# A change to a kernel

A Trainium2 kernel in raw Bass. Each change is traced through the code before it is run; then its result is given, and at the end why.

## The inputs

From the reference program:

~~~python
D_MODEL = 1024
BATCH = 1
SEQ = 256
DEPTH = 2
A_HEADS = 4
A_KEY_DIM = 128
A_VAL_DIM = 128
A_KEY_WIDTH = A_HEADS * A_KEY_DIM
A_WIDTH = A_HEADS * A_VAL_DIM
HGRN_CHUNK = 64
B_WIDTH = D_MODEL - A_WIDTH
B_BLOCKS = 8
B_BLOCK_DIM = B_WIDTH // B_BLOCKS
B_CONV = 4
RG_C = 8.0
C_HEADS = 16
C_HEAD_DIM = D_MODEL // C_HEADS
Q_BLOCK = 128
D_FF = 2816
FFN_CONV = 3
EPS = 1e-6
N_EVEN = (DEPTH + 1) // 2
N_ODD = DEPTH // 2
EVEN_SIZES = (A_KEY_WIDTH, A_KEY_WIDTH, A_WIDTH, A_WIDTH, B_WIDTH, B_WIDTH)
EVEN_IN = sum(EVEN_SIZES)
ODD_SIZES = (D_MODEL, D_MODEL, D_MODEL, C_HEADS)
ODD_IN = sum(ODD_SIZES)
N_MIXERS = 2
N_EVEN_2 = (DEPTH + 1) // 2
N_ODD_2 = DEPTH // 2
MLA_HEADS = 16
QK_NOPE = 64
QK_ROPE = 32
V_DIM = 64
Q_LORA = 384
KV_LORA = 256
MLA_IN = Q_LORA + KV_LORA + QK_ROPE
ROPE_THETA = 10000.0
NEG_INF = -1e30
S5_GROUP = 16
S5_GROUPS = D_MODEL // S5_GROUP
S5_STATE = 64
DT_MIN = 0.001
DT_MAX = 0.1
N_EXPERTS = 8
TOP_K = 2
D_FF_EXPERT = 3584
def setup_inputs(seed=0):
    out = dict(first_inputs(seed))
    for name, value in second_inputs(seed + 1).items():
        if name != "x":
            out[name + "_2"] = value
    return out
def setup_inputs(seed=0):
    import zlib
    import numpy as np
    out = dict(_drawn_inputs(seed))
    spreads = {}
    factors = {'hgrn_lb_logits': 4.924,
     'rg_ba': 8.0,
     'rg_bx': 8.0,
     'ffn_conv_b': 3.364,
     'mix_norm_2': 2.893,
     'mla_q_norm_2': 8.0,
     'mla_kv_norm_2': 5.224,
     's5_lambda_re_2': 64.0,
     's5_lambda_im_2': 26.824,
     's5_log_dt_2': 39.2,
     's5_b_re_2': 59.384,
     's5_b_im_2': 50.248,
     's5_c_re_2': 29.936,
     's5_c_im_2': 51.24,
     'ffn_norm_2': 3.825}
    for name, (base, spread) in spreads.items():
        noise = np.random.default_rng([zlib.crc32(name.encode()), seed]).standard_normal(out[name].shape)
        drawn = base * np.exp(spread * noise) if base else spread * noise
        out[name] = __import__('jax').numpy.asarray(drawn.astype(out[name].dtype))
    for name, factor in factors.items():
        out[name] = (out[name] * factor).astype(out[name].dtype)
    return out
~~~

## The kernel

This version passes the check below. Parts that the changes do not touch are left out, as marked.

~~~python
from contextlib import ExitStack
import numpy as np
import concourse.bass as bass
from concourse import mybir
P = 128
T = 256
D = 1024
KD = D // P
HEADS = 16
HD = D // HEADS
ROPE = 32
EPS = 1e-6
NEG = -1e30
A_HEADS = 4
CHUNK = 64
# ... lines 16 to 19 left out
FF_TILES = FF // P
EXPERTS = 8
FE = 3584
FE_TILES = FE // P
Q_LORA, KV_LORA = 384, 256
S5_TILES = 32
PAIRS = T // 2
SLOTS = 4
SLOT = 6144
# ... lines 29 to 38 stand in the diff
CAP = 88
FT_UNIT = 2
STRIP = 64
F32 = mybir.dt.float32
# ... lines 43 to 52 left out
LINEAR = {
# ... lines 54 to 58 left out
def phase_units(name):
    if name in LINEAR:
        tiles, k = LINEAR[name]
        per = UNIT_TILES if k == KD else tiles
        return [min(per, tiles - t) * k * P for t in range(0, tiles, per)]
# ... lines 64 to 81 left out
FFN = {"ffn0": FF_TILES, "ffn1": FF_TILES, "ffn2": FF_TILES, "moe": EXPERTS * FE_TILES}
FT0, _t = {}, 0
for _name, _c in FFN.items():
    FT0[_name] = _t
    _t += _c
NORMS = [("n1", 8), ("n2", 8), ("n3", 8), ("n4", 8), ("n5", 8), ("n6", 8), ("n7", 8),
# ... lines 88 to 130 left out
    def wait(self, n=None):
        self.eng.wait_ge(self.sem, self.n if n is None else n)
def build_program(nc, a):
    ctx = ExitStack()
    with ctx:
# ... lines 136 to 141 left out
        hT = sb("hT", [P, KD, T])
# ... lines 143 to 163 left out
        rows_in = nc.dram_tensor("rows_in", (EXPERTS * T, D), F32, kind="Internal").ap()
        rows_out = nc.dram_tensor("rows_out", ((EXPERTS + 2) * CAP, D), F32, kind="Internal").ap()
# ... lines 166 to 170 left out
        before = cst[:, CST["before"]:CST["before"] + P]
        pair_row = cst[:, CST["pair"]:CST["pair"] + PAIRS]
# ... lines 173 to 175 left out
        def part(start, tiles=1):
            return scr[:, start * T:(start + tiles) * T]
        ps = ctx.enter_context(nc.psum_tensor("ps", [P, 8, 512], F32))
        def acc(i):
            return ps[:, i // 2, (i % 2) * T:(i % 2) * T + T]
# ... lines 181 to 188 left out
        def sum_of(name):
            return ps[:, 4, 0:T] if name in ("n3", "n7") else acc(0)
# ... lines 191 to 194 left out
        def tokens(n):
            return tok[:, n // 2, n % 2 * 512:n % 2 * 512 + 512]
        def y_sum(d):
            return ps[:, d // 5, d % 5 * CAP:d % 5 * CAP + CAP]
# ... lines 199 to 205 stand in the diff
        lead_act, lead_dve = sem("lead_act"), sem("lead_dve")
        s5_loaded = sem("s5_loaded")
        slot_loaded = [sem(f"slot_loaded{i}") for i in range(SLOTS)]
        slot_free = sem("slot_free")
# ... lines 210 to 222 left out
        up_ready = sem("up_ready")
        gate_init = sem("gate_init")
        gate_conv = sem("gate_conv")
        gate_act = sem("gate_act")
        val_init = sem("val_init")
        conv_step = sem("conv_step")
        hid_ready = sem("hid_ready")
# ... lines 230 to 238 left out
        at = {n: sem("at_" + n) for n in (
# ... lines 240 to 246 left out
        fin = {n: sem("fin_" + n) for n in ("tokens", "root", "row", "rowtaken", "ytaken", "yeready")}
        out_taken = sem("out_taken")
        combined, first_copied = sem("combined"), sem("first_copied")
        moe_loaded = [sem(f"moe_loaded{i}") for i in range(RING)]
        moe_free = sem("moe_free")
        mo = {n: sem("mo_" + n) for n in (
            "sel", "pos", "posm", "flag", "hturned", "htaken", "pick", "gathered", "xready", "place",
            "yetaken", "yturned", "yeready", "spread", "weighted", "pturned", "rows",
            "scattered", "loaded", "ystored", "returned")}
# ... lines 256 to 265 left out
        gbuf, vbuf, hid = ([part(4 * k + i) for i in range(4)] for k in range(3))
        gnorm, vnorm = ([part(24 + 2 * k + i) for i in range(2)] for k in range(2))
        UNITS = FF_TILES // FT_UNIT
        x_half = [[hT[:, 4 * i:4 * i + 4, g * P:(g + 1) * P] for i in range(2)] for g in range(2)]
# ... lines 270 to 342 left out
        ups, downs = [x[:, 0:UP] for x in places], [x[:, UP:UP + DOWN] for x in places]
        hrow = proj[:, 8:16].rearrange("p a n -> p (a n)").rearrange("p (g d) -> p g d", g=2)
        xl = proj[0:CAP, 16:20].rearrange("p a n -> p (a n)")
# ... lines 346 to 353 left out
        def _(sp):
# ... lines 355 to 358 left out
            first = UNIT_TILES // 2 * KD * P
            sp.wait_ge(slot_free, 1)
            sp.dma_start(slots[0][:, 0:first], a["w_even_in"][0, :, 0:first]).then_inc(first_loaded, 16)
            sp.dma_start(slots[0][:, first:], a["w_even_in"][0, :, first:]).then_inc(slot_loaded[0], 16)
            for name in STREAM:
# ... lines 364 to 370 left out
                if fours:
                    with sp.Fori(0, fours) as i:
# ... lines 373 to 388 left out
            def load_tile(h, unit):
                sp.dma_start(places[h], a["w_moe"][bass.ds(unit, 1), :, :].rearrange(
                                 "o p n -> p (o n)")).then_inc(moe_loaded[h], 16)
            for h in range(RING):
                sp.wait_ge(slot_free, left(tile_slots[h]))
                load_tile(h, h)
            with sp.Fori(1, ROUNDS) as i:
                for h in range(RING):
                    sp.wait_ge(moe_free, i * RING + h + 1)
                    load_tile(h, i * RING + h)
# ... lines 399 to 404 left out
        def _(pool):
# ... lines 406 to 410 left out
            for e in range(EXPERTS):
                pool.dma_start(rows_in[e * T:e * T + CAP, :], no_rows).then_inc(mo["scattered"], 16)
            for e in range(EXPERTS - 1, EXPERTS + 2):
                pool.dma_start(rows_out[e * CAP:(e + 1) * CAP, :], no_rows
# ... lines 415 to 420 left out
            for b in (0, 2):
                pool.tensor_copy(mask3[:, b * P:(b + 1) * P], mask).then_inc(at["maskmade"], 1)
            pool.memset(mask3[:, P:2 * P], 0.0).then_inc(at["maskmade"], 1)
            def load(e):
                if e > 2:
                    pool.wait_ge(mo["loaded"], 16 * (e - 2))
                pool.dma_start(xl, rows_in[e * T:e * T + CAP, :]).then_inc(mo["loaded"], 16)
            pool.wait_ge(mo["scattered"], ZEROED)
            pool.wait_ge(mo["rows"], 3)
            for n in range(4):
                pool.indirect_dma_start(
                    out=rows_in, out_offset=bass.IndirectOffsetOnAxis(ap=slot_row[:, n:n + 1], axis=0),
                    in_=hrow[:, n // 2], in_offset=None).then_inc(mo["scattered"], 16)
            pool.wait_ge(mo["scattered"], ZEROED + 16 * 4)
            load(2)
            for e in range(EXPERTS - 1):
# ... lines 437 to 442 stand in the diff
            for n in range(4):
                pool.indirect_dma_start(
                    out=returned[n], out_offset=None, in_=rows_out,
# ... lines 446 to 449 left out
        def _(act):
            own = Order(act, act_own)
            def squares(name, src, ready, first, at_=0):
                for c in range(dict(NORMS)[name]):
                    act.wait_ge(ready, first + c + 1)
                    act.activation(sq[:, at_ + c], src[:, c], ACT.Square).then_inc(sq_ready, 1)
            def root(name):
# ... lines 457 to 460 left out
                act.activation(rms[:, :], sum_of(name), ACT.Sqrt, bias=EPS,
                               scale=1.0 / (P * dict(NORMS)[name])).then_inc(rms_ready, 1)
# ... lines 463 to 465 left out
            def late_norm(name, gain, i0, table=None):
                for c in range(KD):
                    act.wait_ge(x_ready, (X_VERSION[name] - 1) * KD + c + 1)
                    act.activation(hT[:, c], xT[:, c], ACT.Copy, scale=v(gain, i0 + c)
# ... lines 470 to 489 left out
            def post_ffn_norm(no, name):
                for i in range(KD):
                    act.wait_ge(acc_ready, no * KD + i // 2 * 2 + 2)
                    act.activation(sq[:, i], acc(i), ACT.Square).then_inc(sq_ready, 1)
                root(name)
            def hgrn_rglru():
# ... lines 496 to 516 left out
                act.activation(en, bc, ACT.Exp, scale=-1.0).then_inc(hg["exps"], 1)
# ... lines 518 to 551 left out
                for b in range(2):
                    act.wait_ge(hg["total"], b + 1)
                    act.activation(rr[:, b * 512:(b + 1) * 512], ps[:, 4 + b, :], ACT.Sqrt, bias=EPS,
                                   scale=1.0 / P).then_inc(hg["root"], 1)
# ... lines 556 to 618 left out
            def feed_forward(phase, conv):
                layer = {"ffn0": 0, "ffn1": 1}.get(phase, 0)
                def hidden(j, f, i):
                    n = f + FT0[phase]
                    if phase == "moe":
                        act.wait_ge(up_ready, 2 * n + 1)
                        act.activation(gbuf[j % 4], pair(j, 0), ACT.Silu).then_inc(gate_act, 1)
                        return
                    act.wait_ge(up_scaled, 2 * n + 1)
                    if not conv:
                        act.activation(gbuf[j % 4], gnorm[j % 2], ACT.Silu).then_inc(gate_act, 1)
# ... lines 630 to 641 left out
                    act.activation(vbuf[j % 4], vnorm[j % 2], ACT.Identity, bias=bias_v,
                                   scale=tap_v).then_inc(val_init, 1)
# ... lines 644 to 651 left out
            def dense_seven(phase, conv):
                layer = {"ffn0": 0, "ffn1": 1}.get(phase, 0)
                def start(src, dst, half, u, done):
                    for j in range(2):
                        f = 2 * u + j
                        act.activation(dst[:, j], src[:, j], ACT.Identity,
                                       bias=v("ffn_conv_b", (layer * 2 + half) * FF_TILES + f),
                                       scale=v("ffn_conv_w", ((layer * 3 + 2) * 2 + half) * FF_TILES + f)
                                       ).then_inc(done, 1)
                for u in range(UNITS):
                    for k in range(2):
# ... lines 663 to 673 left out
                        elif k == 0:
                            act.wait_ge(up_scaled, SCALED0[phase] + 2 * u + 1)
                            act.activation(acted2[u % 2], scaled2[0], ACT.Silu).then_inc(gate_act, 2)
# ... lines 677 to 717 left out
            def s5_mixer():
                pre_norm("m2")
                def steps(q):
                    if q:
                        act.wait_ge(s5["phase"], q)
                    for j in range(4):
                        act.activation(sv[:, j], pair_row, ACT.Copy,
                                       scale=s5p[:, PHI2, 4 * q + j:4 * q + j + 1]
                                       ).then_inc(s5["steps"], 1)
                def sincos(q):
                    act.wait_ge(s5["phase"], q + 1)
                    act.activation(ss[q % 2], sv, ACT.Sin, scale=TWO_PI_SAFE
# ... lines 730 to 732 left out
                    act.activation(scs[q % 2], scs[q % 2], ACT.Sin, scale=-TWO_PI_SAFE,
# ... lines 734 to 760 left out
                for q in range(KD):
                    act.wait_ge(s5["ysum"], q + 1)
                    act.activation(whole(hT[:, q]), split(sq[:, q]), ACT.Gelu_apprx_tanh
# ... lines 764 to 769 left out
            def take_tokens(half):
                act.wait_ge(mo["hturned"], half + 1)
                for g in range(2):
# ... lines 773 to 775 left out
                    if half == 0:
                        own.wait()
                        own.mark(act.activation(col[:, 26 + g:27 + g], col[:, 24 + g:25 + g], ACT.Copy,
                                                bias=EPS, scale=1.0 / D))
                    own.wait()
                if half:
                    for g in range(2):
                        act.activation(col[:, g:g + 1], col[:, 24 + g:25 + g], ACT.Sqrt,
                                       bias=col[:, 26 + g:27 + g], scale=1.0 / D).then_inc(rt["root"], 1)
                for g in range(2):
# ... lines 786 to 796 stand in the diff
                with act.If(act.value_load(crowded[0:1, 0:1], min_val=0, max_val=1) == 1):
                    for b in range(4):
                        act.wait_ge(rt["spread"], b + 1)
                        act.activation(mixT[:, 2 * b:2 * b + 2].rearrange("p a n -> p (a n)"),
                                       ps[:, b, :], ACT.Copy).then_inc(rt["taken"], 1)
                    for b in range(4):
                        act.wait_ge(rt["hturned"], b + 1)
                        for c in (2 * b, 2 * b + 1):
                            act.activation(hT[:, c], ps[:, 4 + b, c % 2 * T:c % 2 * T + T], ACT.Copy,
                                           scale=v("ffn_norm", 8 + c)).then_inc(rt["taken"], 1)
                    feed_forward("moe", False)
                    act.activation(stat[:, 0, 0:1], ones[:, 0:1], ACT.Sqrt)
                with act.Else():
                    experts_gathered()
                    act.activation(stat[:, 0, 0:1], ones[:, 0:1], ACT.Sqrt)
                    act.wait_ge(moe_free, RING + EXPERTS * FE_TILES)
                    act.activation(ysum[:, 5:8], ps[:, 1, 0:3 * CAP].rearrange("p (a n) -> p a n", a=3),
                                   ACT.Copy).then_inc(fin["ytaken"], 1)
                    act.wait_ge(mo["yturned"], 2 * EXPERTS)
                    act.wait_ge(mo["ystored"], 16 * (EXPERTS - 1))
                    act.activation(ye[:, 512:1024], ps[0:CAP, 3, :], ACT.Copy
                                   ).then_inc(fin["yeready"], 1)
            def router():
# ... lines 820 to 824 left out
                for b in range(2):
                    act.wait_ge(fin["row"], b + 1)
                    act.activation(gain_row[:, b * 512:(b + 1) * 512], ps[:, 6 + b, :], ACT.Copy
                                   ).then_inc(fin["rowtaken"], 1)
            def final_norm():
                for g in range(2):
                    for half in range(2):
                        n = 2 * g + half
                        act.wait_ge(fin["tokens"], n + 1)
# ... lines 834 to 837 left out
                        if half == 0:
                            own.mark(act.activation(col[:, 28 + g:29 + g], col[:, 24 + n:25 + n],
                                                    ACT.Copy, bias=EPS, scale=1.0 / D))
                    own.wait()
                    act.activation(col[:, 4 + g:5 + g], col[:, 25 + 2 * g:26 + 2 * g], ACT.Sqrt,
                                   bias=col[:, 28 + g:29 + g], scale=1.0 / D).then_inc(fin["root"], 1)
            act.wait_ge(cleared, 1)
            own.mark(act.activation(stat[:, 0, 0:1], ones[:, 0:1], ACT.Sqrt))
            for g in range(2):
# ... lines 847 to 850 left out
                act.activation(col[:, g:g + 1], col[:, 24 + g:25 + g], ACT.Sqrt, bias=EPS,
                               scale=1.0 / D).then_inc(lead_act, 1)
# ... lines 853 to 858 left out
            own.mark(act.activation(tiny[:, SPE, 0:4], tiny[:, SPA, 0:4], ACT.Exp, scale=-1.0))
# ... lines 860 to 882 left out
        def _(pe):
# ... lines 884 to 887 left out
            def total(name, at_=0):
                tiles = dict(NORMS)[name]
# ... lines 890 to 917 left out
            def linear(phase, src, ready, first, some=None, ring=WORK, bank0=4):
                tiles, k = LINEAR[phase]
                per = UNIT_TILES if k == KD else tiles
                for i in some or range(tiles):
# ... lines 922 to 926 left out
                    for c in range(k):
                        if i == 0:
                            pe.wait_ge(ready, first + c + 1)
# ... lines 930 to 933 left out
                    if i % per == per - 1 or i == tiles - 1:
                        pe.wait_ge(tile_ready, n + 1)
                        pe.sem_inc(slot_free, 1)
# ... lines 937 to 947 left out
            def feed_forward(phase):
                n_ft = FFN[phase]
                def up(f, i):
                    u, half = f // FT_UNIT, f % FT_UNIT
                    n = UNIT0[phase] + u
                    w = slots[n % SLOTS]
                    if half == 0:
                        pe.wait_ge(slot_loaded[n % SLOTS], LOADED[n] + i * 16)
                    for k in range(2):
                        for c in range(KD):
                            o = ((k * FT_UNIT + half) * KD + c) * P
                            m = pe.matmul(pair(f, k), w[:, o:o + P], hT[:, c], start=c == 0,
                                          stop=c == KD - 1, skip_group_check=True)
                        m.then_inc(up_ready, 1)
                def down(f, i, first=False, last=False):
                    u, half = f // FT_UNIT, f % FT_UNIT
                    w = slots[(UNIT0[phase] + u) % SLOTS]
                    pe.wait_ge(hid_ready, i * 8 + (FT0[phase] + f + 1))
                    for d in range(KD):
                        o = (2 * FT_UNIT * KD + half * KD + d) * P
                        m = pe.matmul(acc(d), w[:, o:o + P], hid[f % 4], start=first and d % 2 == 0,
                                      stop=last, skip_group_check=True)
                        if last:
                            m.then_inc(acc_ready, 1)
                    if half == FT_UNIT - 1 and not last:
                        m.then_inc(slot_free, 1)
# ... lines 974 to 997 left out
                pe.sem_inc(slot_free, 1)
            def dense_seven(phase):
# ... lines 1000 to 1007 left out
                def summed(u, k):
                    t1, t2, t3, t4 = w_sums(phase, u, k)
                    s1, s2, s3, s4 = x_sum
                    def inputs(n):
# ... lines 1012 to 1023 left out
                def up(u, k):
                    pe.wait_ge(up_scaled, SCALED0[phase] + 2 * (u - 1) + k + 1)
                    plain(u, k)
                    summed(u, k)
                def down(u, half):
                    w = slots[(UNIT0[phase] + u) % SLOTS]
                    pe.wait_ge(hid_ready, HID0[phase] + 2 * u + 2)
                    last = u == UNITS - 1 and half == 1
                    for d in range(KD):
                        o = (2 * FT_UNIT * KD + half * KD + d) * P
                        m = pe.matmul(acc(d), w[:, o:o + P], hid2[u % 2][:, half],
                                      start=u == half == 0 and d % 2 == 0, stop=last,
                                      skip_group_check=True)
                        if last:
                            m.then_inc(acc_ready, 1)
                    if half and not last:
                        m.then_inc(slot_free, 1)
# ... lines 1041 to 1068 left out
                pe.sem_inc(slot_free, 1)
            def hgrn_rglru():
                tiles = LINEAR["even_in"][0]
                def project(i):
# ... lines 1073 to 1086 left out
                    if i % UNIT_TILES == UNIT_TILES - 1 or i == tiles - 1:
                        pe.wait_ge(tile_ready, i + 1)
                        pe.sem_inc(slot_free, 1)
# ... lines 1090 to 1180 left out
            def attention(kind, products):
# ... lines 1182 to 1196 left out
                def turn(h):
                    pe.wait_ge(at["prob"], n0 + h + 1)
                    if h >= 2:
                        pe.wait_ge(at[("eventaken", "oddtaken")[h % 2]], p0 + h // 2)
                    for b in range(3):
                        m = pe.transpose(ps[:, 2 + h % 2, b * P:(b + 1) * P],
                                         pbuf[h % 4][:, b * P:(b + 1) * P], ident)
                    m.then_inc(at["pturned"], 1)
# ... lines 1205 to 1236 left out
            def values(phase, src, k, n0):
                units = len(phase_units(phase))
                for half in range(2):
# ... lines 1240 to 1248 left out
                    if units == 2 or half == 1:
                        pe.wait_ge(at["vtile"], n0 + 2 * half + 2)
                        pe.sem_inc(slot_free, 1)
# ... lines 1252 to 1312 left out
            def s5_mixer():
# ... lines 1314 to 1316 left out
                def inputs(q):
# ... lines 1318 to 1347 left out
                def glu(i, chunks):
# ... lines 1349 to 1360 left out
                    if chunks[-1] == KD - 1:
                        m.then_inc(tile_ready, 1)
                        if i % UNIT_TILES == UNIT_TILES - 1 or i == 2 * KD - 1:
                            pe.wait_ge(tile_ready, n + 1)
                            pe.sem_inc(slot_free, 1)
# ... lines 1366 to 1397 left out
                for q in range(KD):
                    if q + 1 < KD:
                        projected((q + 1,))
                        inputs(q + 1)
# ... lines 1402 to 1428 left out
            def router():
# ... lines 1430 to 1440 left out
                for c in range(KD):
# ... lines 1442 to 1444 left out
                    if c % 4 == 3:
                        m.then_inc(fin["row"], 1)
            def experts_dense():
                pe.sem_inc(mo["gathered"], 2 * EXPERTS)
                pe.wait_ge(rt["comb"], 2)
                pe.wait_ge(fin["rowtaken"], 2)
                for e in range(EXPERTS):
                    for g in range(2):
                        m = pe.matmul(acc(e)[:, g * P:(g + 1) * P],
# ... lines 1454 to 1464 left out
                    if c % 2:
                        m.then_inc(rt["hturned"], 1)
                pe.wait_ge(rt["taken"], 4 + KD)
# ... lines 1468 to 1495 stand in the diff
                for c in range(KD):
                    for g in range(2):
                        m = pe.transpose(out_chunk(g, c), xT[:, c, g * P:(g + 1) * P], ident)
                    if c % 4 == 3:
                        m.then_inc(out_turned, 1)
            def experts_gathered():
                def gather(e):
                    pe.wait_ge(mo["pick"], 2 * e + 2)
                    for b in range(2):
                        for k in range(4):
                            c = 4 * b + k
                            for g in range(2):
                                for s in range(0, P, STRIP):
                                    m = pe.matmul(ps[s:s + STRIP, 2 * e + b, k * CAP:(k + 1) * CAP],
                                                  vtok[:, g, c * P + s:c * P + s + STRIP],
                                                  first_picks[e][:, g], start=g == 0, stop=g == 1,
                                                  skip_group_check=True)
                        m.then_inc(mo["gathered"], 1)
                def turn_rows(loads):
                    pe.wait_ge(mo["loaded"], loads)
                    for b in range(2):
                        for k in range(4):
                            for s in range(0, P, STRIP):
                                o = (4 * b + k) * P + s
                                m = pe.matmul(ps[s:s + STRIP, 2 + b, k * CAP:(k + 1) * CAP],
                                              xl[:, o:o + STRIP], ident[0:CAP, 0:CAP],
                                              start=True, stop=True, skip_group_check=True)
                        m.then_inc(mo["gathered"], 1)
                def turn_sums(copies, bank0=6):
                    pe.wait_ge(mo["yetaken"], copies)
                    for d in range(KD):
                        m = pe.transpose(ps[0:CAP, bank0 + d // 4, d % 4 * P:d % 4 * P + P],
# ... lines 1528 to 1530 left out
                def turn_place():
                    pe.wait_ge(mo["weighted"], 2)
                    for g in range(2):
                        m = pe.transpose(ps[0:CAP, 2, g * P:(g + 1) * P], weighted[:, g], ident)
                    m.then_inc(mo["pturned"], 1)
# ... lines 1536 to 1539 left out
                def up(j, loads, inputs=None):
                    pe.wait_ge(moe_loaded[j], loads)
                    for k in range(2):
                        for c in range(KD):
                            if inputs is not None and k == 0 and c % 4 == 0:
                                pe.wait_ge(mo["xready"], inputs + c // 4)
                            for s in range(0, P, STRIP):
                                o = (k * KD + c) * P + s
                                m = pe.matmul(gate_up(j, k)[s:s + STRIP],
                                              ups[j][:, o:o + STRIP], xg[:, c], start=c == 0,
                                              stop=c == KD - 1, skip_group_check=True)
                        m.then_inc(up_ready, 1)
                def down(j, hids):
                    pe.wait_ge(hid_ready, hids)
                    for d in range(KD):
                        for s in range(0, P, STRIP):
                            o = d * P + s
                            m = pe.matmul(y_sum(d)[s:s + STRIP], downs[j][:, o:o + STRIP],
# ... lines 1558 to 1571 stand in the diff
                        pe.wait_ge(mo["yetaken"], copies)
# ... lines 1573 to 1611 stand in the diff
                pe.wait_ge(mo["yeready"], 2 * EXPERTS - 1)
                pe.wait_ge(fin["yeready"], 1)
                for n in range(4):
                    spread(n, 4 + n)
            def experts():
                pe.sem_inc(moe_free, RING)
# ... lines 1618 to 1624 left out
            pe.sem_inc(slot_free, SLOTS)
# ... lines 1626 to 1631 left out
            for c in range(KD):
                if c == KD // 2:
                    pe.wait_ge(lead_dve, 3)
                for g in range(2):
                    m = pe.transpose(acc(c)[:, g * P:(g + 1) * P], vtok[:, g, c * P:(c + 1) * P], ident)
# ... lines 1637 to 1661 left out
        def _(dve):
# ... lines 1663 to 1670 left out
            def gain_tile(name, c, gain, i0, dst=hT):
# ... lines 1672 to 1704 left out
            def hgrn_rglru():
# ... lines 1706 to 1752 left out
                for c in (1, 2):
                    dve.wait_ge(hg["upd"], c + 1)
                    dve.wait_ge(hg["state"], 4 * c - 3)
                    for h in range(A_HEADS):
                        n, last = c * 512 + h * P, h * T + c * CHUNK + CHUNK - 1
# ... lines 1758 to 1859 left out
            def feed_forward(phase, conv):
# ... lines 1861 to 1877 left out
                def hidden(j, f, cb):
# ... lines 1879 to 1890 left out
                    elif cb is not None:
                        dve.wait_ge(up_ready, 2 * n + 2)
                        dve.tensor_tensor(u, pair(j, 1), cb, ALU.mult).then_inc(conv_step, 1)
                        dve.wait_ge(conv_step, n - FT0["moe"] + (3 * FT0["ffn2"] + 1))
# ... lines 1895 to 1898 left out
                    dve.tensor_tensor(hid[j % 4], g, u, ALU.mult).then_inc(hid_ready, 1)
# ... lines 1900 to 1942 left out
            def dense_seven(phase, conv):
# ... lines 1944 to 1961 left out
                def convolve(u, half, src, dst):
                    count, first = 3 * HID0[phase] + 6 * u, half * 2 + 1
# ... lines 1964 to 1970 left out
                    for j in range(2):
                        dve.wait_ge(conv_step, count + first + j)
# ... lines 1973 to 1979 left out
                for u in range(UNITS):
# ... lines 1981 to 1993 left out
                    dve.tensor_tensor(hid2[u % 2], acted2[u % 2], vals2 if conv else scaled2[1], ALU.mult
                                      ).then_inc(hid_ready, 2)
                    dve.wait_ge(hid_ready, HID0[phase] + 2 * u + 2)
# ... lines 1997 to 2061 left out
            def s5_output_step(r):
                tiles = [[x[:, k].rearrange("p q n -> p (q n)").rearrange("p (t c) -> p t c", c=32)
# ... lines 2064 to 2103 left out
            def add_accumulated(no):
                for c in range(KD):
                    dve.wait_ge(acc_ready, no * KD + c // 2 * 2 + 2)
                    dve.tensor_tensor(xT[:, c], xT[:, c], acc(c), ALU.add).then_inc(x_ready, 1)
# ... lines 2108 to 2235 left out
            def slot_rows():
# ... lines 2237 to 2243 left out
                for at_, rows in ((0, T), (4, CAP)):
                    own.mark(dve.scalar_tensor_tensor(
                        out=where[:, 5, at_:at_ + 4].rearrange("p (g k) -> p g k", g=2),
                        in0=tiny[:, IX0:IX0 + 2, 0:2], scalar=float(rows),
# ... lines 2248 to 2250 left out
                dve.tensor_copy(idx[:, 0, :], where[:, 5, :]).then_inc(mo["rows"], 1)
            def picks(e):
                count = cst[:, CST["time"] + T // 2:CST["time"] + T // 2 + CAP]
# ... lines 2254 to 2256 left out
            def final_norm():
                for g in range(2):
                    dve.wait_ge(fin["root"], g + 1)
# ... lines 2260 to 2265 left out
            def experts_gathered():
                count = cst[:, CST["time"] + T // 2:CST["time"] + T // 2 + CAP]
                def take_input(e):
                    for b in range(2):
                        dve.wait_ge(mo["gathered"], 2 * e + b + 1)
                        dve.tensor_tensor(
                            xg[:, 4 * b:4 * b + 4],
                            ps[:, (2 if e else 0) + b, 0:4 * CAP].rearrange("p (c n) -> p c n", c=4),
                            v("ffn_norm", 8 + 4 * b, 4).rearrange("p (c o) -> p c o", o=1
                                                                  ).to_broadcast([P, 4, CAP]),
                            ALU.mult).then_inc(mo["xready"], 1)
                def weights(e):
                    for g in range(2):
                        dve.tensor_scalar(weighted[:, g], count, posm[:, g, e:e + 1],
                                          tiny[:, CB0 + g, e:e + 1], ALU.is_equal, ALU.mult
                                          ).then_inc(mo["weighted"], 1)
# ... lines 2282 to 2288 stand in the diff
                    for d, n in ((0, 5), (5, 3))[0:1 if e == EXPERTS - 1 else 2]:
                        dve.tensor_copy(ysum[:, d:d + n], ps[:, d // 5, 0:n * CAP].rearrange(
                            "p (a n) -> p a n", a=n)).then_inc(mo["yetaken"], 1)
                def take_turned(e):
                    if e:
                        dve.wait_ge(mo["ystored"], 16 * e)
                    for b in range(1 if e == EXPERTS - 1 else 2):
                        dve.wait_ge(mo["yturned"], 2 * e + b + 1)
                        dve.tensor_copy(ye[:, b * 512:(b + 1) * 512],
                                        ps[0:CAP, (2 if e == EXPERTS - 1 else 6) + b, :]
# ... lines 2299 to 2304 left out
                    step(dve.scalar_tensor_tensor(
                        out=tok[:, g], in0=returned[n], scalar=tiny[:, (GB, GA)[k], g:g + 1],
                        in1=tok[:, g] if k else vtok[:, g], op0=ALU.mult, op1=ALU.add))
                take_input(0)
# ... lines 2309 to 2324 stand in the diff
                            take_turned(e - 1)
                        if e == EXPERTS - 2 and f == WEIGHTED_AT:
                            weights(e + 1)
                        if e == EXPERTS - 1 and f == 1:
                            dve.wait_ge(mo["pturned"], 1)
                            dve.tensor_copy(place, ps[0:CAP, 2, 0:T]).then_inc(mo["place"], 1)
# ... lines 2331 to 2336 left out
                for n in range(4):
                    add(n, 4 + n).then_inc(fin["tokens"], 1)
            def experts():
                with dve.If(dve.value_load(crowded[0:1, 0:1], min_val=0, max_val=1) == 1):
                    dve.sem_inc(mo["rows"], 2)
                    dve.sem_inc(mo["yeready"], 2 * EXPERTS)
                    dve.sem_inc(dve_own, 4)
# ... lines 2344 to 2347 left out
                    feed_forward("moe", False)
                    add_accumulated(3)
                    dve.wait_ge(out_turned, 2)
                    for n in range(4):
                        dve.tensor_copy(tokens(n), ps[:, 2 * (n % 2) + n // 2, :]
                                        ).then_inc(fin["tokens"], 1)
# ... lines 2354 to 2362 left out
            for c in range(KD):
                dve.wait_ge(x_turned, c // 2 * 2 + 2)
                dve.tensor_scalar(hT[:, c], acc(c), v("norm_gains", c), None, ALU.mult
# ... lines 2366 to 2389 left out
            for c in range(KD):
                dve.wait_ge(x_turned, KD + c // 2 * 2 + 2)
                dve.tensor_copy(xT[:, c], acc(c)).then_inc(x_ready, 1)
# ... lines 2393 to 2422 left out
    out, at = np.zeros((len(sizes), P, max(sizes)), w.dtype), 0
# ... lines 2424 to 2436 left out
def layouts(i):
# ... lines 2438 to 2443 left out
    odd = i["odd_w_in"][0]
# ... lines 2445 to 2448 left out
    for l in range(2):
        up = i["ffn_w_up"][l]
# ... lines 2451 to 2531 left out
~~~

## The check

Each version is built for the chip and then run in the instruction-level simulator with its race detector on. The run must end, and the outputs must be finite and agree with the reference within bounds. A version can fail by a data race, a semaphore race, a deadlock, NaN or inf, wrong values, a read of memory that it has not written, or a refusal by the build. The simulator fills memory that was never written with NaN and refuses most reads of bytes that still belong to an earlier tile.

## Change 1, to the kernel above

~~~diff
--- before.py
+++ after.py
@@ -29,10 +29,9 @@
 UNIT_TILES = 6
 WORK = 4
 UP, DOWN = 2 * D, D
-RING = 8
-GROUP = 4
-ROUNDS = EXPERTS * FE_TILES // RING
-TURNS = 2 * FE_TILES // RING
+RING = 7
+TURNS = FE_TILES // RING
+ROUNDS = EXPERTS * TURNS
 WEIGHTED_AT = 16
 RETURN_AT = 16
 ZEROED = 16 * (EXPERTS + 3)
@@ -199,7 +198,9 @@
         def pair(f, k):
             return ps[:, 4 + f % 2 * 2 + k, 0:T]
         def gate_up(f, k):
-            return ps[:, 4 + f % 2, k * CAP:(k + 1) * CAP]
+            if f % RING == RING - 1:
+                return ps[:, 2 + k, 4 * CAP:5 * CAP]
+            return ps[:, 4 + f % RING % 2, k * CAP:(k + 1) * CAP]
         small_loaded, late_loaded = sem("small_loaded"), sem("late_loaded")
         x_loaded = [sem(f"x_loaded{g}") for g in range(2)]
         first_loaded = sem("first_loaded")
@@ -437,6 +438,9 @@
                 if e + 3 < EXPERTS:
                     pool.wait_ge(mo["gathered"], 2 * (e + 3))
                     load(e + 3)
+                if e == EXPERTS - 2:
+                    pool.wait_ge(mo["loaded"], 16 * (EXPERTS - 2))
+                    pool.sem_inc(mo["loaded"], 16)
                 pool.wait_ge(mo["yeready"], 2 * e + 2)
                 pool.dma_start(rows_out[e * CAP:(e + 1) * CAP, :], ye).then_inc(mo["ystored"], 16)
             pool.wait_ge(mo["ystored"], 16 * (EXPERTS - 1))
@@ -786,11 +790,11 @@
                     act.activation(vtok[:, g, half * 512:half * 512 + 512], ps[:, g, :], ACT.Copy
                                    ).then_inc(mo["htaken"], 1)
             def experts_gathered():
-                with act.Fori(0, EXPERTS * FE_TILES // 4) as i:
-                    for j in range(4):
-                        n = i * 4 + (FT0["moe"] + j)
+                with act.Fori(0, ROUNDS) as i:
+                    for j in range(RING):
+                        n = i * RING + (FT0["moe"] + j)
                         act.wait_ge(up_ready, 2 * n + 2)
-                        act.activation(gbuf[j][:, 0:CAP], gate_up(j, 0), ACT.Silu
+                        act.activation(gbuf[j % 4][:, 0:CAP], gate_up(j, 0), ACT.Silu
                                        ).then_inc(gate_act, 1)
             def experts():
                 act.wait_ge(mo["flag"], 1)
@@ -1468,28 +1472,26 @@
                 for b in range(4):
                     pe.matmul(ps[:, b, 0:1], ident, mask[:, 0:1], start=True, stop=False,
                               skip_group_check=True)
-                with pe.Fori(0, EXPERTS // 2) as p:
-                    def up(n):
-                        f = n % FE_TILES
-                        pe.wait_ge(moe_loaded[n % RING], p * (16 * TURNS) + 16 * (n // RING + 1))
+                with pe.Fori(0, EXPERTS) as e:
+                    def up(f):
+                        pe.wait_ge(moe_loaded[f % RING], e * (16 * TURNS) + 16 * (f // RING + 1))
                         for k in range(2):
                             for c in range(KD):
                                 o = (k * KD + c) * P
-                                m = pe.matmul(pair(f, k), ups[n % RING][:, o:o + P], hT[:, c],
+                                m = pe.matmul(pair(f, k), ups[f % RING][:, o:o + P], hT[:, c],
                                               start=c == 0, stop=c == KD - 1, skip_group_check=True)
                             m.then_inc(up_ready, 1)
-                    def down(n):
-                        pe.wait_ge(hid_ready, p * (2 * FE_TILES) + (FT0["moe"] + n + 1))
+                    def down(f):
+                        pe.wait_ge(hid_ready, e * FE_TILES + (FT0["moe"] + f + 1))
                         for d in range(KD):
-                            m = pe.matmul(acc(d), downs[n % RING][:, d * P:(d + 1) * P], hid[n % 4],
+                            m = pe.matmul(acc(d), downs[f % RING][:, d * P:(d + 1) * P], hid[f % 4],
                                           start=False, stop=False, skip_group_check=True)
                         m.then_inc(moe_free, 1)
-                    for e in range(2):
-                        up(e * FE_TILES)
-                        for f in range(FE_TILES):
-                            if f + 1 < FE_TILES:
-                                up(e * FE_TILES + f + 1)
-                            down(e * FE_TILES + f)
+                    up(0)
+                    for f in range(FE_TILES):
+                        if f + 1 < FE_TILES:
+                            up(f + 1)
+                        down(f)
                 pe.wait_ge(moe_free, RING + EXPERTS * FE_TILES)
                 pe.sem_inc(acc_ready, KD)
                 pe.wait_ge(x_ready, X_VERSION["mf"] * KD)
@@ -1558,14 +1560,14 @@
                                           hid[j % 4][:, 0:CAP], start=False, stop=False,
                                           skip_group_check=True)
                     m.then_inc(moe_free, 1)
-                def turn(p, i, k, tiles, inputs=None, wrapped=None, last=False):
+                def seven(e, i, last=False):
                     def at(scale, plus):
-                        return p * (TURNS * scale) + i * scale + (k * scale + plus)
-                    for j in tiles:
+                        return e * (TURNS * scale) + i * scale + plus
+                    for j in range(RING):
                         if j + 1 < RING:
-                            up(j + 1, at(16, 16), inputs if j + 1 == GROUP else None)
+                            up(j + 1, at(16, 16))
                         elif not last:
-                            up(0, at(16, 32), wrapped)
+                            up(0, at(16, 32), at(2, 3))
                         down(j, at(RING, FT0["moe"] + j + 1))
                 def open_sums(copies):
                     if copies is not None:
@@ -1573,39 +1575,21 @@
                     for b in range(2):
                         pe.matmul(ps[:, b, 0:1], ident, mask[:, 0:1], start=True, stop=False,
                                   skip_group_check=True)
-                def change(e, rows=True):
-                    if rows:
-                        turn_rows(e * 16 + 16)
+                gather(0)
+                gather(1)
+                up(0, 16, 1)
+                open_sums(None)
+                with pe.Fori(0, EXPERTS - 1) as e:
+                    with pe.Fori(0, TURNS) as i:
+                        seven(e, i)
+                    turn_rows(e * 16 + 16)
+                    pe.wait_ge(fin["rowtaken"], 2)
                     open_sums(e * 2 + 2)
                     turn_sums(e * 2 + 2)
-                def inputs_of(e):
-                    return e * (2 * FE_TILES // GROUP) + 1
-                every, even, odd = range(RING), range(GROUP), range(GROUP, RING)
-                def two(p, first, last):
-                    if first:
-                        turn(p, 0, 0, every)
-                        gather(1)
-                    with pe.Fori(1 if first else 0, 3) as i:
-                        turn(p, i, 0, every)
-                    turn(p, 0, 3, even, inputs_of(2 * p + 1))
-                    if first:
-                        pe.wait_ge(fin["rowtaken"], 2)
-                    if last:
-                        turn_place()
-                    change(2 * p, not last)
-                    turn(p, 0, 3, odd)
-                    with pe.Fori(0, 2 if last else 3) as i:
-                        turn(p, i, 4, every, wrapped=i * 4 + (p * (4 * FE_TILES // GROUP) + 21))
-                    if not last:
-                        change(2 * p + 1)
-                gather(0)
-                up(0, 16, 1)
-                open_sums(None)
-                two(0, True, False)
-                with pe.Fori(1, EXPERTS // 2 - 1) as p:
-                    two(p, False, False)
-                two(EXPERTS // 2 - 1, False, True)
-                turn(EXPERTS // 2 - 1, 2, 4, every, last=True)
+                turn_place()
+                with pe.Fori(0, TURNS - 1) as i:
+                    seven(EXPERTS - 1, i)
+                seven(EXPERTS - 1, TURNS - 1, True)
                 pe.wait_ge(mo["place"], 1)
                 pe.wait_ge(fin["ytaken"], 1)
                 turn_sums(2 * (EXPERTS - 1) + 1, 2)
@@ -2282,7 +2266,7 @@
                 def hidden(e, f):
                     n = e * FE_TILES + FT0["moe"] + f
                     dve.wait_ge(gate_act, n + 1)
-                    dve.tensor_tensor(hid[f % 4][:, 0:CAP], gbuf[f % 4][:, 0:CAP],
+                    dve.tensor_tensor(hid[f % RING % 4][:, 0:CAP], gbuf[f % RING % 4][:, 0:CAP],
                                       gate_up(f, 1), ALU.mult).then_inc(hid_ready, 1)
                 def take_sums(e):
                     dve.wait_ge(moe_free, RING + (e + 1) * FE_TILES)
@@ -2309,16 +2293,16 @@
                 dve.wait_ge(mo["htaken"], 4)
                 for e in range(EXPERTS):
                     for f in range(FE_TILES):
-                        if f % GROUP == 0 and f < FE_TILES - GROUP:
+                        if f % RING == 0 and f < FE_TILES - RING:
                             if f == 0:
-                                dve.wait_ge(mo["xready"], 2 * FE_TILES // GROUP * e + 2)
+                                dve.wait_ge(mo["xready"], 2 * TURNS * e + 2)
                             dve.sem_inc(mo["xready"], 2)
                         if f == FE_TILES - 1 and e < EXPERTS - 1:
                             dve.wait_ge(up_ready, 2 * (e * FE_TILES + FT0["moe"] + f) + 2)
                             take_input(e + 1)
                         hidden(e, f)
-                        if e == 0 and f in (GROUP, GROUP + 1):
-                            g = f - GROUP
+                        if e == 0 and f in (RING, RING + 1):
+                            g = f - RING
                             dve.tensor_scalar(hrow[:, g], vtok[:, g], col[:, 2 + g:3 + g], None,
                                               ALU.mult).then_inc(mo["rows"], 1)
                         if e and f == 0:
~~~

### Trace

1. The hunks in order.
 - Constants: RING 8→7, GROUP removed, TURNS = 28/7 = 4 (was 7), ROUNDS = 8·4 = 32 (was 28).
 - `gate_up`: tile 6 of each seven goes to banks 2 and 3, columns 352–439; the others to bank 4 + (f%7)%2.
 - Pool: an extra `loaded` increment at e = 6.
 - Scalar loop: 32 rounds of seven, `gbuf[j % 4]`.
 - Tensor dense path: one loop over experts, ring index f%7, `hid[f % 4]`.
 - Tensor gathered path: `seven` replaces `turn`, `change`, `two`; both gathers come up front.
 - Vector: buffer index f%7%4, `xready` stepping by sevens, hrow at f = 7, 8.

2. Ring and loader. `sp.Fori(1, ROUNDS)` gives 7 + 31·7 = 224 tiles = 8·28. It waits `moe_free >= i*7+h+1`; the seed is `pe.sem_inc(moe_free, RING)`, so tile i·7+h needs i·7+h+1−7 downs: the down of the slot's previous tile. `moe_loaded[h]` reaches 16·(i+1). `seven` at (e, i) waits for slot j+1 at e·64 + i·16 + 16 = 16·(4e+i+1), which is right. The wrapped `up(0)` waits 16·(4e+i)+32, the next round. `tile_slots` and `places` depend on RING in unprinted lines; seven places against eight take less room.

3. PSUM bytes. CAP·4 = 352 bytes. Banks 2 and 3 columns 352–439 end at 440 of 512, within the bank. `turn_rows` and `gather(1)` outputs use columns 0–351 of banks 2 and 3. `y_sum` occupies bank 0 columns 0–439 and bank 1 columns 0–263. Bank 4 and 5 tiles use columns 0–175. Thus tile 6 overlaps no live column. Flags remain to check: `start=True` clears bits for the whole bank × quadrants.

4. Clears in banks 2 and 3. Tile 6 gate accumulates over c with start at c = 0 in bank 2, up in bank 3. Each 64-partition strip touches its own two quadrants. Could another start in bank 2 or 3 come between? `up(6)` issues as one block on the tensor queue, so no group there is interleaved with another of the same quadrants. `turn_rows` groups each finish before another begins, and the gather's g = 0,1 pairs each finish before another begins in the same quadrants. Could tile 6's start clear bits of the y sums? Those lie in banks 0 and 1. Closed.

5. Why the seventh needs its own bank: `up(j+1)` runs before `down(j)`, so tiles j and j+1 must differ. For j = 0..5 banks alternate 4,5,4,5,4,5; tile 6 is in 2/3; the wrapped tile 0 is in bank 4. While tile 0 is written, tile 6 is read from banks 2/3 and tile 5 from bank 5. Is bank 4 free of tile 4? `down(4)` waited on `hid_ready` of tile 4, whose Vector multiply follows the Silu through `gate_act`. So tile 4's reads are done. For `up(6)`, issued before `down(5)` and after `down(4)`: readers of banks 2/3 include the previous tile 6 (done) and `take_input`.

6. `take_input` against tile 6. Expert e+1's rows come from banks 2, 3 (`2 + b`), written by `turn_rows`. Its tensor program place: after the Fori of `seven`s for e, but the last `seven` of expert e issues `up(0, at(16,32), at(2,3))` inside `j + 1 == RING`, before `down(6)` and before that `turn_rows`. That `up` is the next expert's tile 0 and needs xg of expert e+1. When e's i = 3: the `xready` wait is e·8+3·2+3 = 8e+9, then +1 for c = 4. Vector increments: expert e gives 2 from `take_input(e)` and 2 at f = 0, 7, 14 (f < 21): 2 + 6 = 8 per expert. So 8e+9 is `take_input(e+1)`'s first half.

7. Does that deadlock? `take_input(e+1)` waits `gathered >= 2(e+1)+b+1`. For e = 0 this is `gather(1)`, already issued up front, giving 4. For e = 1, `take_input(2)` needs 5 and 6, made by the first `turn_rows`, which runs after expert 0's sevens. So rows are turned one expert ahead: `turn_rows` at loop e makes expert e+2. It fits Pool: `load(2)` gives 16, matching `e*16+16` at e = 0. At e = 6, `turn_rows(112)`: loads are 2..7, i.e. 6·16 = 96, plus the new Pool increment of 16 gives 112, making a dummy turn. No deadlock here.

8. But then banks 2/3 for expert e+2 are written after expert e, and read by `take_input(e+2)` at f = 27 of expert e+1. Between, tile 6 of expert e+1 is written four times in banks 2/3 at columns 352–439. Do their starts hurt the held rows? `first_mm` clears bits, not data, and the PSUM page of the Trainium skill says unwritten bytes keep their data. Held rows are complete. Data survives.

9. Gather location: `gather(1)` writes `ps[.., 2*1+b]` = banks 2 and 3, and `take_input(1)` reads `(2 if e else 0)+b` = 2, 3. gather(0) writes banks 0, 1; `open_sums(None)` clears and writes those after `up(0,16,1)`, whose waits on `xready` 1 and 2 prove both halves of `take_input(0)` were read. Closed. The first gathers wait `pick` 2 and 4; `first_picks` are made by `picks(e)`, with callers unprinted. `gather(1)` now runs before `up(0)`; were picks(1) made after take_input(0) in Vector order it would still progress, since `take_input(0)` needs only gathered 1 and 2.

10. Bank conflict at `take_input(e+1)`. It runs on Vector after `up_ready` for tile 27 (2n+2, both halves), before `hidden(e, 27)`. Tensor meanwhile: after `up(6)` of round 3 comes `down(5)` in banks 0/1, then `up(0)` in bank 4 waiting on xready. Nothing writes banks 2/3. Scalar, however, on the same `up_ready` runs Silu on `gate_up(6, 0)`: bank 2, columns 352–439. Vector's `take_input` b = 0 reads bank 2, columns 0–351, all partitions. Are the two ordered? Scalar waits only `up_ready, 2*n+2`; Vector waits `up_ready` 2n+2 and `gathered`. `gate_act` is waited on by `hidden`, which comes after `take_input`. Nothing orders them: two engines read one bank × quadrant at once.

11. Is this a fault to the check? The PSUM page of the Trainium skill says the collision covers every pairing, "ScalarE-read with VectorE-read included", columns disjoint or not. On the chip that is PSUM_COLLISION. The check lists data races; whether the simulator's detector flags read against read in a bank is not printed. In the passing code, tile 27 (odd) sat in bank 5 and `take_input` read 2/3, so no such overlap existed.

12. Other same-bank pairs. Ordinary tiles have Silu and multiply ordered by `gate_act`. The old layout kept gate and value of one tile in one bank, with the Vector read behind the Scalar read, yet the next tile's write in another bank. For tile 6 gate and value lie in 2 and 3.

13. xg overwrite. `take_input(e+1)` writes xg after tile 27's up is complete, the last reader of the old xg. The next reader waits 8e+9 and +1. In between, `at(2,3)` for i = 0 is 8e+3, met by the f = 0 increment after `take_input`'s 8e+2; for i = 2, 8e+7/8 is met at f = 14. Vector's wait `2*TURNS*e + 2` at f = 0 is 8e+2. Fine. Three steps cover three wraps.

14. Turn and sums. After the loop for e, tensor holds `up(0)` of e+1 done and `down(6)` of e done, then `turn_rows`. It writes banks 2/3: was the last tile 6 read? `down(6)` waited `hid_ready`, so yes; and `take_input(e+1)` precedes it. xl reuse: `load(e+3)` waits `gathered 2(e+3)`, i.e. the turn making expert e+2: at Pool e = 0 waits 6. At e = 4 it waits 14 and loads expert 7. The dummy turn adds gathered 17, 18, which no wait uses. At e = 6 the dummy re-reads xl, still expert 7's rows; no later load.
 The Pool `wait_ge(loaded, 96)` then `sem_inc(16)` sets 112 after the DMAs complete, so partial counts cannot mix.

15. `open_sums(2e+2)` waits `yetaken`, which `take_sums` raises twice per expert after `moe_free` of 7+28(e+1), met by `down(6)`. `turn_sums` writes banks 6, 7 read by `take_turned(e)`, called in expert e+1; gain_row's reads of 6, 7 precede through `rowtaken`. For the second and later turns bank 6/7 reuse: `take_turned(e-1)` precedes `take_sums(e)` on Vector, and `yetaken` carries it.

16. `turn_place` writes bank 2 columns 0–255 after expert 6, waiting `weighted` 2, raised at e = 6, f = 16. It follows the dummy `turn_rows`; `take_input(7)` already read bank 2 (its `xready` was waited). `place` is copied by Vector at e = 7, f = 1, from bank 2, after `hidden(7,1)`. Could tensor write tile 6 of round 0 (bank 2) then? `up(6)` is issued after `down(4)`, needing `hid_ready` of tile 4, which Vector raises after the place copy in queue order. Queue issue order alone is not completion, but the `hid_ready` increment of later Vector instructions comes from a strict FIFO engine. The final `turn_sums(15, 2)` targets banks 2/3 after `place` and the last hidden. Closed.

17. Buffers: round indices 0..6 map to hid/gbuf 0,1,2,3,0,1,2, then 0. Index 2 (j = 6) then 0: the Scalar write of gbuf[0] for the next tile 0 follows `up(0)`, issued after `down(5)`, so hidden(4) is done. hid[0] rewritten by the next tile 0: `down(4)` was issued before that `up(0)`; its completion precedes `up_ready` on the in-order array. Next tile 1 uses index 1, last tile 5: same. Tile 2 index 2 after tile 6: `up(2)` follows `down(0)` and `down(6)`. Closed. Dense: `hid[f%4]` with 28 divisible by 4 matches `hid[j % 4]`; `slots` f%7 counts 16·(4e+f//7+1). Good. hrow at f = 7, 8 sits in `proj` 8–16, whose overlap with the ring's places is unprinted.

18. Weighing. Semaphore counts, buffers and accumulation bits agree with the code. One unordered pair remains: the Scalar Silu on `gate_up(6, 0)` in bank 2 against Vector's `take_input(e+1)` in bank 2, both released by the same `up_ready` value, at seven expert boundaries. It is a bank conflict between two reads of disjoint columns, near certain to overlap in time. The forecast is a PSUM bank conflict reported as a race; the remaining doubt is whether the check counts two reads.

Verdict before the run: it fails with a data race (chance of passing: 38 in 100).

### Result

The version failed with a data race.

~~~text
PsumBankConflict: PSUM bank conflict (core 0): DVE READ(ps) and the earlier Activation READ(ps) both use PSUM bank 2, partitions 0-31, and nothing orders them: the earlier instruction is Activation instruction #694 and engine DVE is only synchronized with Activation instructions through #693.
Prior Instruction I-1777 : ACT Activation wait:S[up_ready]>=R[Activation_tmp_1774] out=[dt.float32@scr_set+512:[[9728, 128], [1, 88]]] in=[dt.float32@ps_set+1376:[[4096, 128], [1, 88]], 0, 1, 0] func=ActivationFunctionType.Silu  update:S[gate_act]++1
Current Instruction I-12732 : DVE TensorTensor wait:S[mo_gathered]>=3 out=[dt.float32@scr_set+3072:[[9728, 128], [1, 352]]] in=[dt.float32@ps_set+1024:[[4096, 128], [1, 352]], dt.float32@vec_set+488:[[615, 128], [1, 4], [0, 88]]] op=AluOpType.mult  update:S[mo_xready]++1
~~~

## Trying a fix

Step 10 found this: Activation #694, reading `ps_set+1376` in bank 2, is tile 27's Silu; the DVE read at `ps_set+1024` is `take_input(1)`. DVE knows Activation only through #693. A repair can put `take_input` behind that Silu's `gate_act`, at every expert boundary.

~~~diff
--- before.py
+++ after.py
@@ -2299,5 +2299,5 @@
                             dve.sem_inc(mo["xready"], 2)
                         if f == FE_TILES - 1 and e < EXPERTS - 1:
-                            dve.wait_ge(up_ready, 2 * (e * FE_TILES + FT0["moe"] + f) + 2)
+                            dve.wait_ge(gate_act, e * FE_TILES + FT0["moe"] + f + 1)
                             take_input(e + 1)
                         hidden(e, f)
~~~

The Silu itself waits for `up_ready` at 2n + 2, so its `gate_act` carries both the end of the last reads of `xg` and the end of the bank 2 read. `hidden` already relies on that chain. The Silu needs nothing from `take_input`, so no circular wait appears. The remaining risk is a later fault hidden by this stop, such as the dummy `turn_rows` or `turn_place` in banks 2 and 3; their counts and orders hold in the printed code. Chance of passing: 85 in 100.

The patched version stopped with an error in the simulator.

~~~text
RuntimeError: Attempt to update semaphore #250 mo_loaded but it's being used by a software dma
~~~

### A second try, on top of the first

The bank conflict is gone; a second fault that it hid now shows. The simulator refuses an engine update of semaphore #250, `mo_loaded`, because software DMAs use it: `load` issues its copies from the Pool queue with `.then_inc(mo["loaded"], 16)`. The change added `pool.sem_inc(mo["loaded"], 16)` at e = 6, so that `turn_rows(e * 16 + 16)` would find 112 although six loads, experts 2 to 7, give 96. Step 14 let that pass. A repair must leave the semaphore to its DMAs and demand no more than 96. Turning rows only for e = 0 to 5 makes experts 2 to 7; expert 6 then follows outside the loop with the same sevens and sums. A repeated DMA would also raise the count, but only to feed a turn that nobody reads.

~~~diff
--- before.py
+++ after.py
@@ -439,7 +439,4 @@
                     pool.wait_ge(mo["gathered"], 2 * (e + 3))
                     load(e + 3)
-                if e == EXPERTS - 2:
-                    pool.wait_ge(mo["loaded"], 16 * (EXPERTS - 2))
-                    pool.sem_inc(mo["loaded"], 16)
                 pool.wait_ge(mo["yeready"], 2 * e + 2)
                 pool.dma_start(rows_out[e * CAP:(e + 1) * CAP, :], ye).then_inc(mo["ystored"], 16)
@@ -1580,5 +1577,5 @@
                 up(0, 16, 1)
                 open_sums(None)
-                with pe.Fori(0, EXPERTS - 1) as e:
+                with pe.Fori(0, EXPERTS - 2) as e:
                     with pe.Fori(0, TURNS) as i:
                         seven(e, i)
@@ -1587,4 +1584,8 @@
                     open_sums(e * 2 + 2)
                     turn_sums(e * 2 + 2)
+                with pe.Fori(0, TURNS) as i:
+                    seven(EXPERTS - 2, i)
+                open_sums(2 * (EXPERTS - 2) + 2)
+                turn_sums(2 * (EXPERTS - 2) + 2)
                 turn_place()
                 with pe.Fori(0, TURNS - 1) as i:
~~~

The last `turn_rows` now waits for 96, which the six loads supply, and `gathered` ends at 16, the count that `take_input(7)` needs. Expert 6 keeps its 28 tiles, its `yetaken` wait of 14 and its place before `turn_place`, so the other counts stand. New risks are the longer Tensor program and a fault in expert 7 or the final sums, which the stopped run may not have reached. The printed orders there hold. Chance of passing: 87 in 100.

The patched version passed the check.

The pass confirms both patches together: the `gate_act` wait supplies the missing order, and `mo["loaded"]` is left to its DMAs. It was not run on a chip. The patches cure both faults and give up `take_input`'s overlap with tile 27's Silu and the single loop over experts 0 to 6. The first try's "their counts and orders hold" was false: the dummy turn's 112 rested on the refused `sem_inc`. The second try's "must" was too strict in demanding no more than 96: as that try says itself, one more DMA would also raise the count.

## Why change 1 failed

The rule for the first fault is the message's, and step 11 gives the chip's side of it: a ScalarE read and a VectorE read that overlap in time on one bank × quadrant raise PSUM_COLLISION, disjoint columns included. Before the change, `4 + f % 2` put tile 27 in bank 5, away from the rows in banks 2 and 3.

The second fault falls under the simulator's own rule: an engine may not update a semaphore that a software DMA is using. The DMA page of the Trainium skill gives the matching advice, to dedicate one semaphore to DMA. Before the change, `change(2 * p, not last)` skipped the turn of rows for expert 6, so six loads served six turns and no extra increment was needed.

On trn2 hardware the failing kernel would raise the collision error and could read wrong data if the two reads overlap in time; this was not run on a chip.

The trace in hindsight. The forecast was right, by the right cause: step 10 named the pair and the missing `gate_act` order, and step 11 the skill page's rule. The result settles step 11's doubt: the check does flag two reads. Its message shows the first of the seven boundaries, expert 0 to 1; the patched version puts the wait at all seven.

Step 14 was wrong to accept the Pool `sem_inc`. It weighed the count and its order, but not whether an engine may update a semaphore that software DMAs use, and step 18 repeated that the semaphore counts agree. The bank conflict stopped the first run before this fault could show.

Step 5 was wrong, without harm, that tile 5 is still read from bank 5 while the wrapped tile 0 is written: that `up(0)` is issued after `down(5)`, which waited for tile 5's `hid_ready`.

Steps 2, 9 and 17 left `tile_slots`, the callers of `picks` and the overlap of `proj` with the ring to unprinted lines; the patched version's pass reports no fault there. The messages show instructions of the gathered path, so the runs as printed do not prove the dense path's rewritten loop.

To carry over. When a change moves a matmul output into a PSUM bank that already holds other data, list every read and write of that bank and find an order, by one wait or a chain of them, between each two on different engines that share a 32-partition quadrant, reads against reads and disjoint columns included. When it adds a semaphore increment, check who else updates that semaphore: leave one that software DMAs use to the DMAs, and fit the waits to their count.
